# A change to a kernel

A Trainium2 kernel in Tile for eight cores. Each change is traced through the code before it is run; then its result is given, and at the end why.

## The inputs

From the reference program:

~~~python
D_MODEL = 1024
BATCH = 1
SEQ = 512
DEPTH = 1
HEAD_DIM = 64
N_HEADS_SB = 8
N_HEADS_FOX = 8
D_SB = N_HEADS_SB * HEAD_DIM
D_FOX = N_HEADS_FOX * HEAD_DIM
D_FF = 2816
CONV_WIDTH = 3
Q_BLOCK = 128
LN_EPS = 1e-5
DEEPNORM_ALPHA = (2.0 * DEPTH) ** 0.25
DEEPNORM_BETA = (8.0 * DEPTH) ** -0.25
FORGET_BIAS_MEAN = 3.0
SPLIT_SIZES = (D_SB, D_SB, D_SB, D_FOX, D_FOX, D_FOX, N_HEADS_FOX, D_MODEL, D_MODEL)
SPLIT_POINTS = tuple(int(v) for v in np.cumsum(SPLIT_SIZES)[:-1])
N_IN = int(sum(SPLIT_SIZES))
kernel_name = 'hybrid_stickbreak_fox_convglu_deepnorm'
_drawn_inputs = setup_float32
def setup_float32(seed: int = 0) -> dict:
    key = jax.random.key(0)
    ks = jax.random.split(key, 16)
    f32 = jnp.float32
    x = jax.random.normal(ks[0], (BATCH, SEQ, D_MODEL), f32)
    col_scale = np.ones((N_IN,), np.float32)
    bounds = (0,) + SPLIT_POINTS + (N_IN,)
    for idx in (2, 5):
        col_scale[bounds[idx]:bounds[idx + 1]] = DEEPNORM_BETA
    bias_offset = np.zeros((N_IN,), np.float32)
    bias_offset[bounds[6]:bounds[7]] = FORGET_BIAS_MEAN
    w_in = jax.random.normal(ks[1], (DEPTH, D_MODEL, N_IN), f32) * D_MODEL ** -0.5 * jnp.asarray(col_scale)
    b_in = 0.02 * jax.random.normal(ks[2], (DEPTH, N_IN), f32) + jnp.asarray(bias_offset)
    w_proj_sb = jax.random.normal(ks[3], (DEPTH, D_SB, D_MODEL), f32) * D_SB ** -0.5 * DEEPNORM_BETA
    w_proj_fox = jax.random.normal(ks[4], (DEPTH, D_FOX, D_MODEL), f32) * D_FOX ** -0.5 * DEEPNORM_BETA
    w_out = jax.random.normal(ks[5], (DEPTH, D_MODEL, D_MODEL), f32) * D_MODEL ** -0.5 * DEEPNORM_BETA
    ln1_g = 1.0 + 0.02 * jax.random.normal(ks[6], (DEPTH, D_MODEL), f32)
    ln1_b = 0.02 * jax.random.normal(ks[7], (DEPTH, D_MODEL), f32)
    w_up = jax.random.normal(ks[8], (DEPTH, D_MODEL, 2 * D_FF), f32) * D_MODEL ** -0.5
    w_conv = jax.random.normal(ks[9], (DEPTH, CONV_WIDTH, D_FF), f32) * CONV_WIDTH ** -0.5
    b_conv = 0.02 * jax.random.normal(ks[10], (DEPTH, D_FF), f32)
    w_down = jax.random.normal(ks[11], (DEPTH, D_FF, D_MODEL), f32) * D_FF ** -0.5 * DEEPNORM_BETA
    ln2_g = 1.0 + 0.02 * jax.random.normal(ks[12], (DEPTH, D_MODEL), f32)
    ln2_b = 0.02 * jax.random.normal(ks[13], (DEPTH, D_MODEL), f32)
    return {'x': x, 'w_in': w_in, 'b_in': b_in, 'w_proj_sb': w_proj_sb,
            'w_proj_fox': w_proj_fox, 'w_out': w_out, 'ln1_g': ln1_g, 'ln1_b': ln1_b,
            'w_up': w_up, 'w_conv': w_conv, 'b_conv': b_conv, 'w_down': w_down,
            'ln2_g': ln2_g, 'ln2_b': ln2_b}
def setup_float32(seed=0):
    import zlib
    import numpy as np
    out = dict(_drawn_inputs(seed))
    spreads = {}
    factors = {'ln1_b': 2.741, 'b_conv': 8.0, 'ln2_g': 2.892, 'ln2_b': 2.747}
    for name, (base, spread) in spreads.items():
        noise = np.random.default_rng([zlib.crc32(name.encode()), seed]).standard_normal(out[name].shape)
        drawn = base * np.exp(spread * noise) if base else spread * noise
        out[name] = __import__('jax').numpy.asarray(drawn.astype(out[name].dtype))
    for name, factor in factors.items():
        out[name] = (out[name] * factor).astype(out[name].dtype)
    return out
def setup_inputs():
    return {k: jnp.asarray(v).astype(jnp.bfloat16) for k, v in setup_float32(0).items()}
~~~

## The kernel

This version passes the check below.

~~~python
from concourse import mybir
import concourse.bass as bass
from contextlib import ExitStack
G8 = [list(range(8))]
ALPHA = 2.0 ** 0.25
EPS = 1e-5
NEG = -1e30
BF = mybir.dt.bfloat16
F32 = mybir.dt.float32
ACTF = mybir.ActivationFunctionType
ALU = mybir.AluOpType
ENG = mybir.EngineType
FW = [128, 128, 96]
CORES = ("core_a", "core_b", "hbm")
def input_shard_spec():
    return {"w_conv": (None, None, CORES), "b_conv": (None, CORES)}
def kernel(tc, ins, outs):
    nc = tc.nc
    x, out = ins["x"][0], outs[0][0]
    w_in, b_in = ins["w_in"][0], ins["b_in"]
    with (
        tc.sbuf_pool(name="sb", bufs=1) as sb,
        tc.psum_pool(name="ps", bufs=1) as pp,
        tc.manual_schedule(engines={ENG.PE, ENG.DVE, ENG.Activation, ENG.SP}),
        ExitStack() as ctx,
    ):
        def ps(bank, shape=(128, 512), dt=F32):
            return pp.tile(list(shape), dt, tag=f"b{bank}", name=f"ps{bank}")
        def wcols(p, base, n, mul):
            return w_in[:, bass.ds(p * mul + base, n)].rearrange("(t p) c -> p t c", p=128)
        xs = sb.tile([128, 4, 1024], BF, name="xs", tag="xs")
        pa = nc.scalar.partition_id()
        for c in range(2):
            nc.sync.dma_start(out=xs[:, c, :], in_=x[c * 128:(c + 1) * 128, :])
        pid = nc.sync.partition_id()
        brow = sb.tile([128, 2, 2, 64], BF, name="brow")
        brv = sb.tile([128, 130], BF, name="brv")
        bg = sb.tile([128, 2, 128], BF, name="bg")
        for t in (brv, brow, bg):
            nc.vector.memset(t[:], 0.0)
        wf = sb.tile([128, 8, 1], BF, name="wf")
        wqk = sb.tile([128, 8, 2, 2, 64], BF, name="wqk")
        wv = sb.tile([128, 8, 128], BF, name="wv")
        wg = sb.tile([128, 8, 2, 128], BF, name="wg")
        def load_qk(eng, p, h):
            for qk in range(2):
                eng.dma_start(out=wqk[:, :, h, qk, :], in_=wcols(p, (h * 3 + qk) * 512, 64, 64))
        def load_bqk(h):
            nc.sync.dma_start(
                out=brow[0:1, h],
                in_=b_in[0:1, 1536 * h:1536 * h + 1024].rearrange("o (i c) -> o i c", i=2)[:, :, bass.ds(pid * 64, 64)],
            )
        load_qk(nc.scalar, pa, 0)
        for c in range(2, 4):
            nc.scalar.dma_start(out=xs[:, c, :], in_=x[c * 128:(c + 1) * 128, :])
        load_bqk(0)
        nc.sync.dma_start(out=wf[:], in_=wcols(pid, 3072, 1, 1))
        nc.sync.dma_start(out=brv[0:1, 128:129], in_=b_in[0:1, bass.ds(pid + 3072, 1)])
        load_bqk(1)
        load_qk(nc.sync, pid, 1)
        nc.sync.dma_start(
            out=brv[0:1, 0:128].rearrange("o (h c) -> o h c", h=2),
            in_=b_in[0:1, 1024:4096].rearrange("o (h c) -> o h c", h=2)[:, :, bass.ds(pid * 64, 64)],
        )
        for h in range(2):
            nc.sync.dma_start(out=wv[:, :, h * 64:(h + 1) * 64], in_=wcols(pid, (h * 3 + 2) * 512, 64, 64))
        for g in (1, 0):
            nc.sync.dma_start(out=wg[:, :, g, :], in_=wcols(pid, 3080 + g * 1024, 128, 128))
        nc.sync.dma_start(
            out=bg[0:1], in_=b_in[0:1, 3080:5128].rearrange("o (g c) -> o g c", g=2)[:, :, bass.ds(pid * 128, 128)]
        )
        wp = [sb.tile([128, 4, 1024], BF, name=f"wp{h}", tag=f"wp{h}") for h in range(2)]
        for h, nm in ((0, "w_proj_sb"), (1, "w_proj_fox")):
            nc.sync.dma_start(out=wp[h][:], in_=ins[nm][0].rearrange("(p t) n -> p t n", t=4))
        xr = sb.tile([128, 512], BF, name="xr")
        for h in range(2):
            nc.sync.dma_start(out=xr[64 * h:64 * h + 64, :], in_=x[bass.ds(pid * 64, 64), 512 * h:512 * h + 512])
        lnp = sb.tile([128, 2, 512], BF, name="lnp")
        lnw = sb.tile([8, 512], BF, name="lnw")
        lnr = sb.tile([16, 128], BF, name="lnr")
        cw = sb.tile([4, 352], BF, name="cw")
        nc.sync.dma_start(out=cw[0:3, :], in_=ins["w_conv"][0])
        nc.sync.dma_start(out=cw[3:4, :], in_=ins["b_conv"][:, :])
        for i, nm in enumerate(("ln1_g", "ln1_b")):
            nc.sync.dma_start(out=lnr[8 * i:8 * i + 8, :], in_=ins[nm].rearrange("a (m p) -> (a m) p", p=128))
        for i, nm in enumerate(("ln1_g", "ln1_b", "ln2_g", "ln2_b")):
            nc.sync.dma_start(out=lnw[2 * i:2 * i + 2, :], in_=ins[nm].rearrange("a (h n) -> (a h) n", h=2))
        def gate_on(d, dep):
            tc.add_manual_dep(
                d.ins, dep.ins.name, mybir.DependencyInfo(mybir.DependencyClass.Sync, mybir.DependencyReason.DATA),
                reason="bulk load behind an exchange",
            )
        wout = sb.tile([128, 8, 1024], BF, name="wout")
        wup = sb.tile([128, 8, 2, 352], BF, name="wup")
        wd = sb.tile([128, 8, 3, 1024], BF, name="wd")
        wdv = ins["w_down"][0].rearrange("(r f) n -> f r n", r=8)
        def load_wout(dep, hs):
            for h in hs:
                d = nc.sync.dma_start(
                    out=wout[:, 2 * h:2 * h + 2, :],
                    in_=ins["w_out"][0, 256 * h:256 * h + 256, :].rearrange("(t p) n -> p t n", p=128),
                )
                if dep is not None:
                    gate_on(d, dep)
        def load_wd(dep, j, hs):
            for h in hs:
                d = nc.sync.dma_start(
                    out=wd[0:FW[j], 2 * h:2 * h + 2, j, :], in_=wdv[j * 128:j * 128 + FW[j], 2 * h:2 * h + 2, :]
                )
                gate_on(d, dep)
        load_wout(None, range(2))
        def const(name, dt, base_val, sel=None, eng=nc.gpsimd):
            t = sb.tile([128, 128], dt, name=name)
            eng.memset(t[:], base_val)
            if sel is not None:
                op, fill, step, mult = sel
                nc.gpsimd.affine_select(
                    out=t[:], in_=t[:], compare_op=op, fill=fill, base=0, pattern=[[step, 128]], channel_multiplier=mult
                )
            return t
        wz = sb.tile([128, 512], BF, name="wz")
        nc.vector.memset(wz[:], 0.0)
        ident = const("ident", BF, 0.0, (ALU.not_equal, 1.0, -1, 1), nc.vector)
        tri_neg = const("tri_neg", BF, -1.0, (ALU.is_ge, 0.0, -1, 1), nc.vector)
        neg1 = const("neg1", BF, -1.0, None, nc.vector)
        m_sb = const("m_sb", BF, 0.0, (ALU.is_gt, NEG, 1, -1), nc.vector)
        m_fq = const("m_fq", BF, 0.0, (ALU.is_ge, NEG, -1, 1), nc.vector)
        ones = sb.tile([128, 512], BF, name="ones")
        nc.gpsimd.memset(ones[:], 1.0)
        zf = sb.tile([128, 512], F32, name="zf")
        nc.gpsimd.memset(zf[:], 0.0)
        pairm = const("pairm", F32, 0.0, (ALU.not_equal, 1.0 / 1024, -1, 1))
        for b in (64, -64):
            nc.gpsimd.affine_select(
                out=pairm[:], in_=pairm[:], compare_op=ALU.not_equal, fill=1.0 / 1024, base=b, pattern=[[-1, 128]],
                channel_multiplier=1,
            )
        sel = sb.tile([8, 4, 2, 64], BF, name="sel")
        nc.gpsimd.memset(sel[:], 0.0)
        nc.gpsimd.affine_select(
            out=sel[:], in_=sel[:], compare_op=ALU.not_equal, fill=1.0, base=0, pattern=[[-2, 4], [-1, 2], [0, 64]],
            channel_multiplier=1,
        )
        eps = sb.tile([128, 1], F32, name="eps")
        nc.vector.memset(eps[:], EPS)
        dum = sb.tile([128, 8], F32, name="dum")
        def preload(func, col):
            nc.scalar.activation(dum[:, col:col + 1], eps[:], func)
        preload(ACTF.Softplus, 0)
        def warm(bank, n):
            w = ps(bank)
            for _ in range(n):
                nc.tensor.matmul(w[:], wz[:, 0:128], wz[:], start=True, stop=True)
        warm(7, 5)
        xT = sb.tile([128, 8, 512], BF, name="xT")
        fp_ = ps(4)
        qkp = [ps(5), ps(6)]
        qT = sb.tile([128, 512], BF, name="qT")
        kT = sb.tile([128, 512], BF, name="kT")
        def trans(c):
            tp = ps(c, (128, 8, 128), BF)
            for k in range(8):
                nc.tensor.transpose(tp[:, k, :], xs[:, c, k * 128:(k + 1) * 128], ident[:])
            cs = slice(c * 128, (c + 1) * 128)
            n = 8 if c < 2 else 5
            nc.vector.tensor_copy(xT[:, 0:n, cs], tp[:, 0:n, :])
            if n < 8:
                nc.scalar.copy(xT[:, n:8, cs], tp[:, n:8, :])
        def forget(c):
            cs = slice(c * 128, (c + 1) * 128)
            for k in range(8):
                nc.tensor.matmul(fp_[:, cs], wf[:, k, :].to_broadcast([128, 128]), xT[:, k, cs], start=(k == 0), stop=False)
            nc.tensor.matmul(fp_[:, cs], brv[:, 128:129].to_broadcast([128, 128]), ones[:, 0:128], start=False, stop=True)
        def qk_mm(h, ks, cs=slice(0, 512)):
            p = qkp[h]
            for k in ks:
                nc.tensor.matmul(p[:, cs], wqk[:, k, h].rearrange("p i c -> p (i c)"), xT[:, k, cs], start=(k == 0), stop=False)
            if 7 in ks:
                nc.tensor.matmul(p[:, cs], brow[:, h].rearrange("o i c -> o (i c)"), ones[:, cs], start=False, stop=True)
        def qk_out(h):
            p = qkp[h]
            nc.vector.tensor_scalar(qT[64 * h:64 * h + 64, :], p[0:64, :], 0.125, None, ALU.mult)
            nc.scalar.copy(kT[64 * h:64 * h + 64, :], p[64:128, :])
        def qk_c(c):
            qk_mm(0, range(8), slice(128 * c, 128 * c + 128))
        trans(0)
        trans(1)
        qk_c(0)
        qk_c(1)
        trans(2)
        forget(0)
        qk_c(2)
        trans(3)
        forget(1)
        forget(2)
        qk_c(3)
        qk_out(0)
        forget(3)
        qk_mm(1, range(0, 2))
        zsb = [ps(0), ps(1), ps(2, (128, 256))]
        spt = [sb.tile([128, w], BF, name=f"sp{i}") for i, w in enumerate((512, 512, 256))]
        pst = [sb.tile([128, w], BF, name=f"psb{i}") for i, w in enumerate((512, 512, 256))]
        LOC = [(0, 0), (1, 0), (2, 0), (1, 384)]
        FLOC = {3: (0, 0), 2: (1, 0), 1: (2, 0), 0: (1, 384)}
        def blk(ts, j, a=0, b=None):
            t, o = LOC[j]
            return ts[t][:, o + a:o + (512 - 128 * j if b is None else b)]
        def fblk(i, a=0):
            t, o = FLOC[i]
            return zqb[t][:, o + a:o + 128 * (i + 1)]
        for j in range(4):
            nc.tensor.matmul(
                blk(zsb, j), kT[0:64, 128 * j:128 * j + 128], qT[0:64, 128 * j:512], start=(j != 3), stop=False,
                skip_group_check=True,
            )
        for j in (0, 1, 3, 2):
            nc.tensor.matmul(blk(zsb, j, 0, 128), ident[:], m_sb[:], start=False, stop=True, skip_group_check=True)
        for i in range(3):
            nc.scalar.activation(spt[i][:], zsb[i][:], ACTF.Softplus)
        lsp = sb.tile([128, 512], F32, name="lsp")
        nc.scalar.activation(lsp[:], fp_[:], ACTF.Softplus, scale=-1.0)
        ncum = sb.tile([128, 512], F32, name="ncum")
        nc.vector.tensor_tensor_scan(ncum[:], lsp[:], zf[:], 0.0, ALU.add, ALU.add)
        qk_mm(1, range(2, 8))
        qk_out(1)
        preload(ACTF.Exp, 1)
        vp = [ps(b, (128, 2, 128)) for b in (3, 7)]
        vv = sb.tile([128, 4, 128], BF, name="vv")
        def v_mm(c):
            o = vp[c // 2][:, c % 2, :]
            for k in range(8):
                nc.tensor.matmul(o, xT[:, k, c * 128:(c + 1) * 128], wv[:, k, :], start=(k == 0), stop=False)
            nc.tensor.matmul(o, ones[:, 0:128], brv[:, 0:128], start=False, stop=True)
        for j in range(4):
            nc.tensor.matmul(blk(zsb, j), tri_neg[:], blk(spt, j), start=False, stop=(j == 3), skip_group_check=True)
            for jj in range(j + 1, 4):
                nc.tensor.matmul(
                    blk(zsb, j, 128 * (jj - j)), neg1[:], blk(spt, jj), start=False, stop=(jj == 3), skip_group_check=True
                )
        for i in range(3):
            nc.scalar.activation(pst[i][:], zsb[i][:], ACTF.Exp)
        zqb = [ps(4), ps(5), ps(6, (128, 256))]
        for i in (3, 2, 1, 0):
            nc.tensor.matmul(
                fblk(i), qT[64:128, 128 * i:128 * i + 128], kT[64:128, 0:128 * (i + 1)], start=(i != 0), stop=False,
                skip_group_check=True,
            )
        for i in (3, 2, 1, 0):
            nc.tensor.matmul(fblk(i, 128 * i), ident[:], m_fq[:], start=False, stop=True, skip_group_check=True)
        zc = sb.tile([128, 4, 512], F32, name="zc")
        mx = sb.tile([128, 4], F32, name="mx")
        nmx = sb.tile([128, 4], F32, name="nmx")
        den = sb.tile([128, 4], F32, name="den")
        rden = sb.tile([128, 4], F32, name="rden")
        pf = sb.tile([128, 4, 512], BF, name="pf")
        def fox_max(i):
            W = 128 * (i + 1)
            nc.vector.tensor_tensor_reduce(
                zc[:, i, 0:W], fblk(i), ncum[:, 0:W], 1.0, -3e38, ALU.add, ALU.max, accum_out=mx[:, i:i + 1]
            )
            nc.vector.tensor_scalar(nmx[:, i:i + 1], mx[:, i:i + 1], -1.0, None, ALU.mult)
            nc.scalar.activation(
                pf[:, i, 0:W], zc[:, i, 0:W], ACTF.Exp, bias=nmx[:, i:i + 1], accum_out=den[:, i:i + 1]
            )
        def fox_norm(i):
            W = 128 * (i + 1)
            nc.vector.reciprocal(rden[:, i:i + 1], den[:, i:i + 1])
            nc.vector.tensor_scalar(pf[:, i, 0:W], pf[:, i, 0:W], rden[:, i:i + 1], None, ALU.mult)
        for c in range(4):
            v_mm(c)
        for i in (3, 2, 1, 0):
            fox_max(i)
        fox_norm(3)
        fox_norm(2)
        for h in range(2):
            nc.vector.tensor_copy(vv[:, 2 * h:2 * h + 2, :], vp[h][:])
        fox_norm(1)
        fox_norm(0)
        ptt = sb.tile([128, 4, 512], BF, name="ptt")
        ptb = [ps(4, (128, 7, 128), BF), ps(6, (128, 3, 128), BF)]
        PT0 = {3: (0, 0), 2: (0, 4), 1: (1, 0), 0: (1, 2)}
        def fox_t(i):
            t, o = PT0[i]
            for j in range(i + 1):
                nc.tensor.transpose(ptb[t][:, o + j, :], pf[:, i, 128 * j:128 * j + 128], ident[:])
        def fox_tc(i, cp):
            t, o = PT0[i]
            return cp(ptt[:, 0:i + 1, 128 * i:128 * i + 128], ptb[t][:, o:o + i + 1, :])
        ob = [ps(3), ps(7)]
        oT = sb.tile([128, 512], BF, name="oT")
        gs = [sb.tile([128, 512], BF, name=f"gs{g}") for g in range(2)]
        def gate_mm(g, z, ks):
            for k in ks:
                nc.tensor.matmul(z[:], wg[:, k, g, :], xT[:, k, :], start=(k == 0), stop=False)
            if 7 in ks:
                nc.tensor.matmul(z[:], bg[:, g, :], ones[:], start=False, stop=True)
        gz = [ps(0), ps(5)]
        fox_t(3)
        fox_t(2)
        fox_tc(3, nc.vector.tensor_copy)
        for j in (0, 1, 3, 2):
            nc.tensor.matmul(
                ob[0][0:64, 128 * j:512], vv[:, j, 0:64], blk(pst, j), start=(j == 0), stop=(j == 2), skip_group_check=True
            )
        fox_t(1)
        fox_t(0)
        fox_tc(2, nc.scalar.copy)
        fox_tc(1, nc.vector.tensor_copy)
        fox_tc(0, nc.vector.tensor_copy)
        osb = nc.scalar.copy(oT[0:64, :], ob[0][0:64, :])
        gate_mm(1, gz[1], range(0, 2))
        for i in (3, 2, 1, 0):
            for j in range(i + 1):
                nc.tensor.matmul(
                    ob[1][64:128, 128 * i:128 * i + 128], vv[:, j, 64:128], ptt[:, j, 128 * i:128 * i + 128],
                    start=(j == 0), stop=(j == i), skip_group_check=True,
                )
        ofx = nc.vector.tensor_copy(oT[64:128, :], ob[1][64:128, :])
        gate_mm(1, gz[1], range(2, 8))
        gev1 = nc.vector.tensor_copy(gs[1][:], gz[1][:])
        gate_mm(0, gz[0], range(0, 8))
        gev = nc.scalar.copy(gs[0][:], gz[0][:])
        oa = [sb.tile([128, 4, 64], BF, name=f"oa{h}") for h in range(2)]
        ga = [sb.tile([128, 8, 64], BF, name=f"ga{g}") for g in range(2)]
        xgt = sb.tile([128, 4, 8, 2, 64], BF, name="xgt", tag="xs")
        ag = [sb.tile([128, 8, 64], BF, name=f"ag{j}") for j in range(3)]
        col = tc.collective(
            replica_groups=G8,
            shared_outs=[oa[0][:], oa[1][:], ga[0][:], ga[1][:], xgt[:]] + [a[0:w] for a, w in zip(ag, FW)], sems=11,
        )
        cc = ctx.enter_context(col)
        def send(dst, src, sem, **pat):
            inc = cc.remote_dma_broadcast_einops(dst, src, remote_sem=cc.sems[sem], **pat)
            cc.wait_inc(cc.sems[sem], inc, acquire=[dst])
        for h in (0, 1):
            send(oa[h][:], oT[64 * h:64 * h + 64, :], h, rearrange="R (p t) (S f) -> S (R p) t f", sizes=dict(t=4, S=8))
        for g in (1, 0):
            send(ga[g][:], gs[g][:], 2 + g, rearrange="R p (S f) -> S p R f", sizes=dict(S=8))
        load_wout(gev1, range(2, 3))
        load_wout(gev, range(3, 4))
        for g in range(2):
            nc.sync.dma_start(
                out=wup[:, :, g, :],
                in_=ins["w_up"][0][:, bass.ds(pid * 352 + g * 2816, 352)].rearrange("(t p) c -> p t c", p=128),
            )
        gt = sb.tile([128, 2, 512], F32, name="gt")
        for g in (1, 0):
            nc.scalar.activation(gt[:, g, :], ga[g][:].rearrange("p r f -> p (r f)"), ACTF.Tanh, scale=0.5)
        ar = sb.tile([128, 512], F32, name="ar")
        nc.vector.tensor_scalar(ar[:], xr[:], ALPHA, None, ALU.mult)
        cp = ps(5, (128, 32), BF)
        for j in range(3):
            nc.tensor.transpose(cp[0:FW[j], 4 * j:4 * j + 4], cw[:, 128 * j:128 * j + FW[j]], ident[0:4, 0:4])
        nc.tensor.transpose(cp[:, 12:28], lnr[:], ident[0:16, 0:16])
        pc = sb.tile([128, 28], F32, name="pc")
        for j in range(3):
            nc.vector.tensor_copy(pc[0:FW[j], 4 * j:4 * j + 4], cp[0:FW[j], 4 * j:4 * j + 4])
        nc.vector.tensor_copy(pc[:, 12:28], cp[:, 12:28])
        preload(ACTF.Sqrt, 2)
        mgh = sb.tile([128, 512], BF, name="mgh")
        mgs = sb.tile([128, 512], BF, name="mgs")
        mg = [sb.tile([128, 4, 64], BF, name=f"mg{a}") for a in range(2)]
        yp = {(1, 0): ps(3, (128, 4, 64)), (1, 1): ps(7, (128, 4, 64)), (0, 0): ps(1, (128, 4, 64)), (0, 1): ps(2, (128, 4, 64))}
        for h in (1, 0):
            for a in range(2):
                for m in range(4):
                    c0 = (4 * a + m) * 128
                    for t in range(4):
                        nc.tensor.matmul(yp[h, a][:, m, :], wp[h][:, t, c0:c0 + 128], oa[h][:, t, :], start=(t == 0), stop=(t == 3))
                hs = slice(256 * a, 256 * a + 256)
                nc.vector.scalar_tensor_tensor(
                    (mgh if h else mgs)[:, hs], gt[:, h, hs], 1.0, yp[h, a][:].rearrange("p m s -> p (m s)"), ALU.add, ALU.mult
                )
                if h == 0:
                    nc.vector.tensor_tensor(mg[a][:].rearrange("p m s -> p (m s)"), mgs[:, hs], mgh[:, hs], ALU.add)
        mp = ps(4)
        for k in range(8):
            for h in range(2):
                nc.tensor.matmul(
                    mp[64 * h:64 * h + 64, :], mg[k // 4][:, k % 4, :], wout[:, k, 512 * h:512 * h + 512],
                    start=(k == 0), stop=(k == 7), skip_group_check=True,
                )
        def ln_stats(acc, ascale, res, rscale, name, fill):
            z = sb.tile([128, 512], F32, name=f"z{name}")
            sq = sb.tile([128, 512], F32, name=f"sq{name}")
            st = sb.tile([128, 2, 2], F32, name=f"st{name}")
            for h in range(2):
                s_ = slice(256 * h, 256 * h + 256)
                if rscale is None:
                    i0, sc, i1 = acc[:, s_], ascale, res[:, s_]
                else:
                    i0, sc, i1 = res[:, s_], rscale, acc[:, s_]
                nc.vector.scalar_tensor_tensor(z[:, s_], i0, sc, i1, ALU.mult, ALU.add, accum_out=st[:, h, 0:1])
                nc.scalar.activation(sq[:, s_], z[:, s_], ACTF.Square, accum_out=st[:, h, 1:2])
            warm(0, fill[0])
            sp_ = ps(3, (128, 2))
            for h in range(2):
                nc.tensor.matmul(sp_[:], pairm[:], st[:, h, :], start=(h == 0), stop=(h == 1))
            warm(0, fill[1])
            ms = sb.tile([128, 6], F32, name=f"ms{name}")
            nc.vector.tensor_copy(ms[:, 0:2], sp_[:])
            nc.vector.scalar_tensor_tensor(ms[:, 2:3], ms[:, 0:1], ms[:, 0:1], ms[:, 1:2], ALU.mult, ALU.subtract)
            nc.scalar.activation(ms[:, 3:4], ms[:, 2:3], ACTF.Sqrt, scale=-1.0, bias=eps[:])
            nc.vector.reciprocal(ms[:, 4:5], ms[:, 3:4])
            return z, ms
        xt1 = [sb.tile([128, 2, 64], BF, name=f"xt1{h}") for h in range(4)]
        z1, ms1 = ln_stats(mp, 0.5, ar, None, "1", (4, 4))
        u1 = sb.tile([128, 512], BF, name="u1")
        for a in range(2):
            nc.vector.tensor_scalar(
                u1[:, 256 * a:256 * a + 256], z1[:, 256 * a:256 * a + 256], ms1[:, 0:1], ms1[:, 4:5], ALU.subtract, ALU.mult
            )
        for kk in range(4):
            tp = ps((6, 7, 1, 2)[kk], (128, 2, 64), BF)
            nc.tensor.transpose(tp[:].rearrange("p h s -> p (h s)"), u1[:, 128 * kk:128 * kk + 128], ident[:])
            for h in range(2):
                k = 4 * h + kk
                gc, bc = pc[:, 12 + k:13 + k], pc[:, 20 + k:21 + k]
                if h == 0:
                    x1e = nc.scalar.activation(xt1[kk][:, h, :], tp[:, h, :], ACTF.Identity, scale=gc, bias=bc)
                else:
                    nc.vector.tensor_scalar(xt1[kk][:, h, :], tp[:, h, :], gc, bc, ALU.mult, ALU.add)
            send(
                xgt[:, kk].rearrange("p r h s -> p r (h s)"), xt1[kk][:].rearrange("p h s -> p (h s)"), 4 + kk,
                repeat="R p f -> S p R f",
            )
        preload(ACTF.Gelu, 3)
        lb = []
        for i in range(4):
            b = ps((3, 4, 7, 6)[i])
            nc.tensor.matmul(b[:], sel[:, i].rearrange("r h s -> r (h s)"), lnw[:], start=True, stop=True)
            lb.append(b)
        x1 = sb.tile([128, 512], F32, name="x1")
        nc.vector.tensor_tensor(x1[:], u1[:], lb[0][:], ALU.mult)
        nc.vector.tensor_tensor(x1[:], x1[:], lb[1][:], ALU.add)
        for i in range(2):
            nc.scalar.copy(lnp[:, i, :], lb[2 + i][:])
        load_wd(x1e, 0, range(3))
        up = {}
        UB = {(0, 0): 0, (0, 1): 1, (0, 2): 2, (1, 0): 4, (1, 1): 5, (1, 2): 3}
        def up_mm(g, j, kks=range(4)):
            if (g, j) not in up:
                up[g, j] = ps(UB[g, j])
            mm = None
            for kk in kks:
                for h in range(2):
                    mm = nc.tensor.matmul(
                        up[g, j][0:FW[j], :], wup[:, 4 * h + kk, g, j * 128:j * 128 + FW[j]],
                        xgt[:, kk, :, h, :], start=(kk == 0 and h == 0), stop=(kk == 3 and h == 1),
                    )
            return mm
        cg = [sb.tile([128, 512], F32, name=f"cg{j}") for j in range(3)]
        hg = [sb.tile([128, 512], BF, name=f"hg{j}") for j in range(3)]
        aT = [sb.tile([128, 512], BF, name=f"aT{j}") for j in range(3)]
        def conv(j):
            w = FW[j]
            u, t = up[0, j], cg[j]
            tap = lambda i: pc[0:w, 4 * j + i:4 * j + i + 1]
            nc.scalar.activation(t[0:w, :], u[0:w, :], ACTF.Identity, scale=tap(2), bias=tap(3))
            nc.vector.scalar_tensor_tensor(t[0:w, 1:512], u[0:w, 0:511], tap(1), t[0:w, 1:512], ALU.mult, ALU.add)
            nc.vector.scalar_tensor_tensor(t[0:w, 2:512], u[0:w, 0:510], tap(0), t[0:w, 2:512], ALU.mult, ALU.add)
        for kk in range(3):
            for j in range(3):
                up_mm(0, j, (kk,))
        mm = up_mm(0, 0, (3,))
        load_wd(mm, 0, range(3, 4))
        conv(0)
        up_mm(0, 1, (3,))
        conv(1)
        nc.scalar.activation(hg[0][:], cg[0][:], ACTF.Gelu)
        up_mm(0, 2, (3,))
        conv(2)
        nc.scalar.activation(hg[1][:], cg[1][:], ACTF.Gelu)
        nc.scalar.activation(hg[2][0:96, :], cg[2][0:96, :], ACTF.Gelu)
        preload(ACTF.Sqrt, 4)
        for j in range(3):
            w = FW[j]
            mm = up_mm(1, j, range(0, 2))
            if j == 0:
                load_wd(mm, 1, range(0, 2))
            up_mm(1, j, range(2, 4))
            mul = nc.vector.tensor_tensor(aT[j][0:w, :], up[1, j][0:w, :], hg[j][0:w, :], ALU.mult)
            send(ag[j][0:w], aT[j][0:w, :], 8 + j, rearrange="R p (S f) -> S p R f", sizes=dict(S=8))
            load_wd(mul, *[(1, range(2, 4)), (2, range(2)), (2, range(2, 4))][j])
        ctx.close()
        dp = ps(0)
        for j in range(3):
            for r in range(8):
                for h in range(2):
                    nc.tensor.matmul(
                        dp[64 * h:64 * h + 64, :], ag[j][0:FW[j], r, :], wd[0:FW[j], r, j, 512 * h:512 * h + 512],
                        start=(j == 0 and r == 0), stop=(j == 2 and r == 7), skip_group_check=True,
                    )
        fat = sb.tile([128, 2, 8, 256], BF, name="fat", tag="wp0")
        fa = [fat[:, h] for h in range(2)]
        ov = out.rearrange("(r s) (h n) -> h s r n", r=8, h=2)
        z2, ms2 = ln_stats(dp, None, x1, ALPHA, "2", (0, 0))
        u2 = sb.tile([128, 512], BF, name="u2")
        y2 = sb.tile([128, 512], BF, name="y2")
        nc.vector.scalar_tensor_tensor(ms2[:, 5:6], ms2[:, 0:1], -1.0, ms2[:, 4:5], ALU.mult, ALU.mult)
        nc.scalar.activation(u2[:, 256:512], z2[:, 256:512], ACTF.Identity, scale=ms2[:, 4:5], bias=ms2[:, 5:6])
        nc.vector.tensor_scalar(u2[:, 0:256], z2[:, 0:256], ms2[:, 0:1], ms2[:, 4:5], ALU.subtract, ALU.mult)
        with tc.collective(replica_groups=G8, shared_outs=fa, sems=2) as cc:
            for c in range(2):
                s_ = slice(256 * c, 256 * c + 256)
                nc.vector.tensor_tensor(u2[:, s_], u2[:, s_], lnp[:, 0, s_], ALU.mult)
                nc.vector.tensor_tensor(y2[:, s_], u2[:, s_], lnp[:, 1, s_], ALU.add)
                inc = cc.remote_dma_broadcast_einops(fa[c], y2[:, s_], remote_sem=cc.sems[c], repeat="R p f -> S p R f")
                cc.wait_inc(cc.sems[c], inc, acquire=[fa[c]])
        for c in range(2):
            for h, eng in enumerate((nc.sync, nc.scalar)):
                eng.dma_start(out=ov[h][:, :, 256 * c:256 * c + 256], in_=fa[c][64 * h:64 * h + 64])
~~~

## The check

Each version is built for the chip and then run in the instruction-level simulator with its race detector on. The run must end, and the outputs must be finite and agree with the reference within bounds. A version can fail by a data race, a semaphore race, a deadlock, NaN or inf, wrong values, a read of memory that it has not written, or a refusal by the build. The simulator fills memory that was never written with NaN and refuses most reads of bytes that still belong to an earlier tile. Tile gives a tile its slot at its first write; tiles of one tag take their slots in the order in which the code first writes them, while other ready work may be reordered; a deadlock over slots is found when the kernel is built. The race detector takes semaphore waits and drains, with what follows from them, as order. Queue order serves between TensorE's matmuls and transposes, except in the row-tile case below; on another engine it does not order a compute instruction's write after an earlier compute instruction's read, whatever the distance. It also counts as data races, when nothing orders them, two engines on one PSUM bank and 32-partition quadrant, reads included; two matmuls from different row tiles of one tiling mode into one bank and quadrant; and two Pool instructions in which different Q7 cores both read or both write the same 16 partitions, the cores being counted from each operand's start partition. A wait on an engine's compute instruction covers its earlier compute instructions. Most reads of SBUF or PSUM bytes last written under another tensor's name are refused, padding included.

## Change 1, to the kernel above

~~~diff
--- before.py
+++ after.py
@@ -1,5 +1,6 @@
 from concourse import mybir
 import concourse.bass as bass
+from concourse.libnrt import PhysicalAddress, get_dma_mask_from_physical, logical_to_physical_core_id
 from contextlib import ExitStack
 G8 = [list(range(8))]
 ALPHA = 2.0 ** 0.25
@@ -404,7 +405,7 @@
             nc.vector.reciprocal(ms[:, 4:5], ms[:, 3:4])
             return z, ms
         xt1 = [sb.tile([128, 2, 64], BF, name=f"xt1{h}") for h in range(4)]
-        z1, ms1 = ln_stats(mp, 0.5, ar, None, "1", (4, 4))
+        z1, ms1 = ln_stats(mp, 0.5, ar, None, "1", (3, 6))
         u1 = sb.tile([128, 512], BF, name="u1")
         for a in range(2):
             nc.vector.tensor_scalar(
@@ -430,6 +431,7 @@
             b = ps((3, 4, 7, 6)[i])
             nc.tensor.matmul(b[:], sel[:, i].rearrange("r h s -> r (h s)"), lnw[:], start=True, stop=True)
             lb.append(b)
+        warm(0, 4)
         x1 = sb.tile([128, 512], F32, name="x1")
         nc.vector.tensor_tensor(x1[:], u1[:], lb[0][:], ALU.mult)
         nc.vector.tensor_tensor(x1[:], x1[:], lb[1][:], ALU.add)
@@ -500,13 +502,26 @@
         nc.vector.scalar_tensor_tensor(ms2[:, 5:6], ms2[:, 0:1], -1.0, ms2[:, 4:5], ALU.mult, ALU.mult)
         nc.scalar.activation(u2[:, 256:512], z2[:, 256:512], ACTF.Identity, scale=ms2[:, 4:5], bias=ms2[:, 5:6])
         nc.vector.tensor_scalar(u2[:, 0:256], z2[:, 0:256], ms2[:, 0:1], ms2[:, 4:5], ALU.subtract, ALU.mult)
+        for c in range(2):
+            s_ = slice(256 * c, 256 * c + 256)
+            nc.vector.tensor_tensor(u2[:, s_], u2[:, s_], lnp[:, 0, s_], ALU.mult)
+            nc.vector.tensor_tensor(y2[:, s_], u2[:, s_], lnp[:, 1, s_], ALU.add)
+        def phys(core):
+            return logical_to_physical_core_id(core, 0)
         with tc.collective(replica_groups=G8, shared_outs=fa, sems=2) as cc:
-            for c in range(2):
-                s_ = slice(256 * c, 256 * c + 256)
-                nc.vector.tensor_tensor(u2[:, s_], u2[:, s_], lnp[:, 0, s_], ALU.mult)
-                nc.vector.tensor_tensor(y2[:, s_], u2[:, s_], lnp[:, 1, s_], ALU.add)
-                inc = cc.remote_dma_broadcast_einops(fa[c], y2[:, s_], remote_sem=cc.sems[c], repeat="R p f -> S p R f")
-                cc.wait_inc(cc.sems[c], inc, acquire=[fa[c]])
+            for arm in tc.SwitchCoreId(engines=[ENG.Pool], n=128):
+                r = arm.logical % 8
+                chip = arm.logical - r
+                dst = PhysicalAddress.from_phys(phys(chip))
+                masks = [get_dma_mask_from_physical(phys(chip + k), phys(chip)) for k in range(8)]
+                for c in range(2):
+                    cc.remote_dma(
+                        fa[c][:, r, :], y2[:, 256 * c:256 * c + 256], remote_sem=cc.sems[c], pid=dst.pnc,
+                        routing_id=dst.rid, dma_engine_mask=masks[r],
+                    )
+                if r == 0:
+                    for c in range(2):
+                        cc.wait_inc(cc.sems[c], sum(m.bit_count() for m in masks), acquire=[fa[c]])
         for c in range(2):
             for h, eng in enumerate((nc.sync, nc.scalar)):
                 eng.dma_start(out=ov[h][:, :, 256 * c:256 * c + 256], in_=fa[c][64 * h:64 * h + 64])
~~~

### Trace

1. The diff, in order.
 - Import: three names from `concourse.libnrt`; no buffer.
 - `ln_stats(mp, ..., (3, 6))`: bank 0 warm matmuls go from 4 and 4 to 3 and 6.
 - `warm(0, 4)` after the `lb` loop: a new tile on PSUM tag `b0`, four matmuls from `wz`.
 - The `u2`/`y2` loop moves from inside the last collective to in front of it; same slices.
 - `phys(core)`: a helper.
 - Inside the collective: `tc.SwitchCoreId(engines=[ENG.Pool], n=128)` with one `cc.remote_dma` per half into `fa[c][:, r, :]`, and `cc.wait_inc` only under `if r == 0`. Removed: the broadcast and the wait that ran on every core.
 - The closing output DMAs are unchanged and read `fa[c]` on SP and Activation queues.

2. Warm counts. `w = ps(bank)` makes a fresh `[128, 512]` F32 tile of 2 KiB, which is one bank. Every matmul has `start=True, stop=True`, with `wz[:, 0:128]` and `wz[:]`, both filled by `nc.vector.memset(wz[:], 0.0)`. Counts of 3 and 6 change only how often zeros are written. `sp_` is bank 3 and is not touched. Nothing reads the warm tile, so the values cannot matter.

3. Does the added `warm(0, 4)` collide with a user of bank 0? Tag `b0` in order: `trans(0)`, `zsb[0]`, `gz[0]`, the two warm tiles of `ln_stats` "1", the new warm tile, `up[0,0]`, then `dp`. The last engine read before the warm tiles is `gev = nc.scalar.copy(gs[0][:], gz[0][:])`, whose release stands before the first `ln_stats` warm tile. The new tile is written only by TensorE, full-height with K=128, so no row tiles are involved. `up[0,0]` is first written after it in code order, on the same engine, and opens with `start=(kk == 0 and h == 0)`. The `lb` banks 3, 4, 7 and 6 are disjoint. No cycle: the new tile waits for nothing that waits on it.

4. The moved arithmetic. For c=0: `u2[:, 0:256]` was written by `nc.vector.tensor_scalar`; for c=1: `u2[:, 256:512]` by `nc.scalar.activation`. Both are traced before the loop, and each pair writes `u2` then `y2`. `lnp[:, 0]` and `lnp[:, 1]` come from `nc.scalar.copy(lnp[:, i, :], lb[2 + i][:])`. All operands are SBUF, start at partition 0, and are ordered by tile access history. `y2` is complete in program order before either transfer is traced, so the sender's read gets its dependency on the VectorE writes.

5. The transfer shapes. `fat` is `[128, 2, 8, 256]`, so `fa[c]` is `[128, 8, 256]` and `fa[c][:, r, :]` is `[128, 256]`; source `y2[:, 256*c:256*c+256]` is `[128, 256]`, both BF. r=0 gives column block 0, r=3 block 3, r=7 block 7. The old pattern `"R p f -> S p R f"` put sender R at that same block, so the placement at the receiver agrees. The mapping `out.rearrange("(r s) (h n) -> h s r n", ...)` still fits.

6. Which core receives? For logical core 0: r=0, `chip`=0, dst = core 0. For core 3: r=3, `chip`=0, dst = core 0. For core 7: dst = core 0 again. `dst = PhysicalAddress.from_phys(phys(chip))` does not depend on r. So eight senders fill all eight blocks of both halves on core 0, and no transfer names core 1 to core 7 as destination. The removed broadcast carried an `S` axis, which reached every core.

7. The count on core 0. Is `sum(m.bit_count() for m in masks)` what arrives? Sender k passes `dma_engine_mask=masks[k]`, and the receiver sums the bits over k = 0..7, one semaphore per half. That agrees if each enabled engine posts one increment. The Trainium skill says each participating engine's last descriptor is a strongly ordered +1 landing after that engine's data; the remote form's own counting is in the helper, which is not printed. On core 0 the wait carries `acquire=[fa[c]]`, so the output DMAs there follow the landing.

8. Cores 1 to 7: what orders or fills their `fa`? In arm r=3 the Pool stream issues two sends; no `cc.wait_inc` is traced there. Nothing increments `cc.sems[c]` there, so leaving out the wait avoids a hang. After the collective, `eng.dma_start(out=ov[h]..., in_=fa[c][64 * h:64 * h + 64])` sits outside the switch and outside any core test. It runs on every core, for h=0,1 and c=0,1, and reads all `128 x 2 x 8 x 256` elements.

9. What do those bytes hold on core 3? `fat` has `tag="wp0"`, with bufs=1. The slot's former tile is `wp[0]`, `[128, 4, 1024]` BF, 8192 bytes per partition; `fat` is 2*8*256*2 = 8192 bytes. The overlap is complete. `wp[0]` was written by `nc.sync.dma_start(out=wp[h][:], ...)` and read by the `yp` matmuls. No local instruction writes `fat` anywhere: its only writers are the remote transfers. Could a local self-copy fill block r on core 3? No, step 6 shows the target is core 0 also for the sender's own block. So on core 3 every byte of `fat` is last written under the name of `wp0`.

10. Could the acquisition in arm r=0 close this for others? It is traced and may satisfy the build's history that `fat` has a writer, so a build refusal does not follow. At run time core 3 does not execute that arm, and an acquisition writes no bytes. The rule that most reads of bytes last written under another tensor's name are refused applies to the SP and Activation DMAs on that core.

11. Weighing. Warm changes, shapes and the moved arithmetic close. Bookkeeping of a wait present in one arm only, and the remote helper's readiness handshake, rest on lines not printed; a race there is possible, not shown. The certain fault on any schedule is that seven cores read `fat` with nothing having written it, in a slot still holding `w_proj_sb`. If those reads were allowed, those cores would store weights as output, which would be wrong values. The forecast is a refused stale read in the final output DMAs on a core other than core 0.

Verdict before the run: it reads memory that it has not written, or goes out of bounds (chance of passing: 20 in 100).

### Result

The version read memory that it had not written, or went out of bounds.

~~~text
concourse.bass_interp.WorkerFailure: Worker process crashed during simulation: 3 (exit code 1), 4 (exit code 1), 6 (exit code 1), 8 (exit code 1)
Worker 3 raised RuntimeError: Attempt to read data for sbuf tensor fat_876 (id: 92) accessed memory that's potentially conflicting with
- wp0_135 (line 73, id: 14)
(The other workers' errors are in this exception's `raised`, and on stderr.)
~~~

## Trying a fix

Steps 8 and 9 found it: the final `eng.dma_start` reads `fa[c]` on every core, yet only core 0 receives. Hence Worker 3's `fat_876` (id 92) conflicts with `wp0_135` (id 14, line 73). The output DMAs belong under `r == 0`, on the engine the switch already names, Pool.

~~~diff
--- before.py
+++ after.py
@@ -523,5 +523,6 @@
                     for c in range(2):
                         cc.wait_inc(cc.sems[c], sum(m.bit_count() for m in masks), acquire=[fa[c]])
-        for c in range(2):
-            for h, eng in enumerate((nc.sync, nc.scalar)):
-                eng.dma_start(out=ov[h][:, :, 256 * c:256 * c + 256], in_=fa[c][64 * h:64 * h + 64])
+                        for h in range(2):
+                            nc.gpsimd.dma_start(
+                                out=ov[h][:, :, 256 * c:256 * c + 256], in_=fa[c][64 * h:64 * h + 64]
+                            )
~~~

Cores 1 to 7 no longer read `fat`; on core 0 each Pool DMA follows its arm's announced count, after both local sends have been issued. Three risks remain. The check may compare the output of every core, of which seven now write none. The sum of mask bits may differ from the real count, which the first fault hid. The build may refuse a plain DMA inside an arm. The first risk weighs most. Chance of passing: 60 in 100.

The patched version passed the check.

The pass confirms that seven cores need not read `fat`, and that core 0's count and the plain DMAs inside the arm hold in the simulator; the patched version was not run on a chip. The patch cures the fault by removing the reads. It gives up issuing the output from the SP and Activation queues. Cores 1 to 7 now write no output, and the pass suggests that theirs is not compared.

## Why change 1 failed

The deciding rule is the check's: most reads of SBUF or PSUM bytes last written under another tensor's name are refused, and those of the output DMAs are among them. Before the change, the `repeat="R p f -> S p R f"` push filled all eight blocks on every core, and each core's output DMAs waited for the count through `acquire=[fa[c]]`. A chip would simply move the old weight bytes; core 0's `fat` is filled by the eight senders, so for its result only the checker objects.

The trace in hindsight. Step 6 decided it, with steps 8 and 9 carrying it to the refused read; the 8192-byte overlap recounts correctly.

Step 8 reaches a true end, no hang, by a false reason, "Nothing increments `cc.sems[c]` there": a dependent after the join waits for the largest count over the arms on every core, and the join pads the arms that announced less up to it. Leaving the announcement out of those arms avoids a hang only because of that padding. In the patched version the dependent DMAs stand inside the arm and wait for that arm's count.

Step 11's "which would be wrong values" was a guess: the patched version stores nothing on those cores and is accepted, so their output is likely not compared; weights there were not run.

Step 7 rested on the helper's unprinted counting. The race that step 11 left possible concerns the sends and the announced count, which are also in the patched version; it ran clean in the simulator.

To carry over. When a broadcast to all cores becomes a send to one, check every later read of the receive buffer that still runs on all cores: without a write to that buffer on such a core, local or remote, it finds the slot's earlier tile there, or memory that was never written.
